# A change to a kernel

A Trainium2 kernel in raw Bass. Each change is traced through the code before it is run; then its result is given, and at the end why.

## The inputs

From the reference program:

~~~python
D_MODEL = 1024
BATCH = 1
SEQ = 512
DEPTH = 2
GRID_W = 64
CTX_LEN = 256
HEAD_DIM = 64
NA_HEADS = 6
NA_DIM = NA_HEADS * HEAD_DIM
NA_ROWS = 8
NA_COLS = 16
NA_QBLOCK = 16
NA_KSPAN = 32
HG_HEADS = 6
HG_DK = 64
HG_DV = 64
HG_DIM = HG_HEADS * HG_DV
HG_CHUNK = 64
CONV_DIM = 256
CONV_WIDTH = 3
MIX_DIM = NA_DIM + HG_DIM + CONV_DIM
N_EXPERTS = 16
EXPERT_DIM = 512
EC_CAPACITY_FACTOR = 2
ROPE_BASE = 10000.0
NORM_EPS = 1e-6
N_MOD = 6
N_A_LAYERS = DEPTH // 2
N_B_LAYERS = DEPTH - N_A_LAYERS
A_HEADS = D_MODEL // (2 * HEAD_DIM)
A_VDIM = 2 * HEAD_DIM
A_QK_WIDTH = A_HEADS * 2 * HEAD_DIM
A_V_WIDTH = A_HEADS * A_VDIM
B_HEADS = D_MODEL // HEAD_DIM
B_WIDTH = B_HEADS * HEAD_DIM
FFN_HIDDEN = 256 * ((8 * D_MODEL // 3 + 255) // 256)
BLOCK_Q = 128
NUM_BUCKETS = 32
MAX_DISTANCE = 128
N_MOD_2 = 9
EPS = 1e-6
_drawn_inputs = setup_inputs
def setup_inputs(seed=0):
    out = dict(first_inputs(seed))
    for name, value in second_inputs(seed + 1).items():
        if name != "x":
            out[name + "_2"] = value
    return out
def setup_inputs(seed=0):
    import zlib
    import numpy as np
    out = dict(_drawn_inputs(seed))
    spreads = {}
    factors = {'na_q_norm': 8.0,
     'na_k_norm': 8.0,
     'na_rpb': 6.395,
     'hg_norm': 3.269,
     'norm_g_2': 7.381,
     'a_lambda_2': 37.638,
     'a_subln_g_2': 25.517,
     'kv_ada_b_2': 7.976,
     'kv_norm_g_2': 8.0,
     'final_g_2': 8.079}
    for name, (base, spread) in spreads.items():
        noise = np.random.default_rng([zlib.crc32(name.encode()), seed]).standard_normal(out[name].shape)
        drawn = base * np.exp(spread * noise) if base else spread * noise
        out[name] = jnp.asarray(drawn.astype(out[name].dtype))
    for name, factor in factors.items():
        out[name] = (out[name] * factor).astype(out[name].dtype)
    return out
~~~

## The kernel

This version passes the check below. Parts that the changes do not touch are left out, as marked.

~~~python
from contextlib import ExitStack
import numpy as np
import concourse.bass as bass
from concourse import mybir
F32 = mybir.dt.float32
I32 = mybir.dt.int32
U32 = mybir.dt.uint32
F32R = mybir.dt.float32r
ALU = mybir.AluOpType
ACT = mybir.ActivationFunctionType
AX = mybir.AxisListType.X
P = 128
# ... lines 13 to 15 left out
NTOK = NLAT + NCTX
# ... lines 17 to 20 left out
GRID_W, NA_ROWS, NA_COLS = 64, 8, 16
RPB_R, RPB_C = 2 * NA_ROWS - 1, 2 * NA_COLS - 1
# ... lines 23 to 26 left out
CAP_LAT, CAP_CTX = 2 * NLAT // N_EXP, 2 * NCTX // N_EXP
# ... lines 28 to 32 left out
N_BUCKETS, MAX_DIST = 32, 128
EPS = 1e-6
NEG = -1e30
SLOTS = 8
TILE = KT * P
# ... lines 38 to 40 left out
PT = {}
# ... lines 42 to 44 left out
T_Q, T_K, T_HQ, T_F, T_G = PT[Q0], PT[K0], PT[HQ0], PT[FF0], PT[G0]
N_PT = len(PT)
TT = NTOK // P
NA_DIM = NA_HEADS * DH
def param_columns():
    at, col = {}, 0
# ... lines 51 to 55 left out
        at[name] = col
# ... lines 57 to 60 left out
    at, col = {}, 0
    for name, n in [("ident", P), ("ones", P), ("blk", P), ("iota", NLAT), ("ctx0", 1),
                    ("causal", P), ("masks", 2 * P), ("eps", 1), ("eps12", 1)]:
        at[name] = col
# ... lines 65 to 97 left out
    at = (r + 1 - up) * RPB_C + np.clip(kc - qc + NA_COLS - 1, 0, RPB_C - 1)
# ... lines 99 to 101 left out
def bucket_onehot():
    rel = 2 * P - 1 - np.arange(REL_W)
    n = np.maximum(rel, 0)
    half = N_BUCKETS // 2
# ... lines 106 to 135 left out
        self.sem = ctx.enter_context(nc.semaphore(name))
        self.count = 0
    def reserve(self, n):
        base = self.count
        self.count += n
        return base
def build(nc, wtile, wmod, wshift, conds, params, consts, rope, onehot, biases, x_in, out, dbg=None, dbg_name="X", upto=99, limit=10 ** 9):
    with ExitStack() as ctx:
# ... lines 144 to 149 left out
        X = sb_split("X", KT * NTOK)
        H = sb_split("H", 8192)
        ring = sb_split("ring", SLOTS * TILE)
        PB = sb_split("PB", 23552)
        par = sb("par", N_PARAM)
        con = sb("con", N_CONST)
        modc = sb("modc", 2 * 72 + 36)
        modn = sb("modn", 2 * 72)
        mods, cur = (modc, modn), [0]
        coef = sb("coef", 64)
# ... lines 160 to 182 left out
        act_step, dve_step, pool_step = sig("act_step"), sig("dve_step"), sig("pool_step")
# ... lines 184 to 225 left out
        expo_ready, decay_ready, cell_ready = sig("expo_ready"), sig("decay_ready"), sig("cell_ready")
        prod_ready, hid_split = sig("prod_ready"), sig("hid_split")
        gate_log, gate_low, gate_key, gate_sig = sig("gate_log"), sig("gate_low"), sig("gate_key"), sig("gate_sig")
        gate_bound, gate_full, scan_ready = sig("gate_bound"), sig("gate_full"), sig("scan_ready")
# ... lines 230 to 235 left out
        pt = lambda i, a=0, b=NTOK: PB[:, i * NTOK + a:i * NTOK + b]
# ... lines 237 to 273 left out
        V = lambda eng, ins: chain(eng, dve_step, ins)
        A = lambda eng, ins: chain(eng, act_step, ins)
# ... lines 276 to 322 left out
        def add_bias(eng, which, width, col, n, bias):
            for w in range(width):
                at = mods[which][:, 72 * w + col:72 * w + col + n]
# ... lines 326 to 412 left out
        class LoadedSquares:
# ... lines 414 to 450 left out
            def add(self, eng, k):
# ... lines 452 to 481 left out
        class Squares:
# ... lines 483 to 506 left out
            def one(self, eng, k, w):
# ... lines 508 to 540 left out
        def norm_modulate(weight, shift, scale, with_ctx, squares, split=None, temp=None, saved=None, weights=None, flowing=True, loads=None, emitted=None):
# ... lines 542 to 546 left out
            at = temp if split else (lambda k, a, b: Hv[:, k, a:b])
# ... lines 548 to 550 left out
            def vec(eng):
# ... lines 552 to 561 left out
                for k in range(KT):
                    for a, b, w in parts:
                        by = coef[:, 8 * w + k:8 * w + k + 1] if shift is not None else weight[:, k:k + 1]
# ... lines 565 to 621 left out
        def weight_parts(g0, n, high=lambda j: small_R[:, (j % 2) * TILE:(j % 2 + 1) * TILE], ahead=2, settled=None):
            low = lambda g: ring_R[:, (g % SLOTS) * TILE:(g % SLOTS + 1) * TILE]
# ... lines 624 to 631 left out
            def split_low(eng, j):
                eng.wait_ge(high_ready.sem, hi0 + j + 1)
                nc.vector.tensor_tensor(low(g0 + j), slot(g0 + j), high(j).bitcast(F32), ALU.subtract).then_inc(low_ready.sem, 1)
# ... lines 635 to 644 left out
        def project(name, first, n, src, dest, with_ctx, scale=1.0, weights=None, normed=None, beside=None, form=None, loads=None, needs=None, inside=None, more=0, early=None):
# ... lines 646 to 675 left out
            def sca(eng):
                for j in range(0 if weights else 2):
                    split_high(eng, j)
                for j in range(n):
# ... lines 680 to 684 left out
                    func, by = form(j)
# ... lines 686 to 845 left out
        class InputTiles:
# ... lines 847 to 869 left out
            def sca(self, eng, j):
# ... lines 871 to 879 left out
                nc.scalar.activation(work[:, 0:end], work[:, 0:end], ACT.Exp, scale=-0.5).then_inc(head_root.sem, 1)
            def squares(self, eng, j):
# ... lines 882 to 889 left out
                if i >= 2:
                    eng.wait_ge(head_scaled.sem, self.b_sc + i - 1)
                if self.l == 0 and i == 1:
                    eng.wait_ge(rel_saved.sem, 16)
                nc.scalar.activation(self.work(i)[:, 0:end], pt(tile, 0, end), ACT.Square).then_inc(head_squared.sem, 1)
            def vec(self, eng, j):
# ... lines 896 to 903 left out
                nc.vector.scalar_tensor_tensor(pt(tile, 0, end), pt(tile, 0, end), weight, self.work(i)[:, 0:end], ALU.mult, ALU.mult).then_inc(head_scaled.sem, 1)
# ... lines 905 to 930 left out
            def fetch(self, eng):
                eng.wait_ge(head_scaled.sem, self.b_sc + self.n)
# ... lines 933 to 950 left out
            def move(self, eng):
                for p in range(1, NA_TILES):
                    eng.dma_start(BT[p], biases[self.l, :, p * BIAS_PAIR:(p + 1) * BIAS_PAIR]).then_inc(bias_loaded[p].sem, 16)
                    if p == 1:
                        end = self.end
                        if self.l == 0:
                            eng.wait_ge(rel_saved.sem, 16)
                            eng.dma_start(rel_rows, rel_once.broadcast_to([A_HEADS, P, REL_W])).then_inc(rel_spread.sem, 16)
# ... lines 959 to 963 left out
        def attention(units, S, ET, stats, sc_sets, odd_on_act=False, outputs=None):
            n = len(units)
            NS = len(sc_sets)
            B = lambda s, k=n: s.reserve(k)
            n_pre = [sum(units[x]["pre_a"] is not None for x in range(u)) for u in range(n + 1)]
            b_sr, b_tk, b_cs = B(scores_ready), B(scores_taken), B(ctx_scaled, n_pre[n])
            b_mx, b_ex, b_or, b_oc = B(max_ready), B(exp_ready), B(out_ready), B(out_copied)
# ... lines 971 to 979 left out
            b_rc, b_sc = B(recip_ready), B(scale_copied, n_t[n])
            scale = lambda u: small[:, u % 2 * P:(u % 2 + 1) * P]
# ... lines 982 to 985 left out
            def ten(eng):
# ... lines 987 to 996 left out
                def turn(u):
                    eng.wait_ge(exp_ready.sem, b_ex + u + 1)
# ... lines 999 to 1036 left out
            def sca(eng):
# ... lines 1038 to 1054 left out
                def copy_scale(u):
                    if u >= 0 and turned[u]:
# ... lines 1057 to 1059 left out
                        nc.scalar.copy(scale(u), ob(u)[:, P:2 * P]).then_inc(scale_copied.sem, 1)
# ... lines 1061 to 1080 left out
            def vec(eng):
# ... lines 1082 to 1096 left out
                for u in range(n + 2):
                    if 1 <= u <= n:
                        eng.wait_ge(exp_ready.sem, b_ex + u)
# ... lines 1100 to 1109 left out
                    if u >= 2:
# ... lines 1111 to 1113 left out
                        if turned[x]:
                            eng.wait_ge(scale_copied.sem, b_sc + n_t[x] + 1)
# ... lines 1116 to 1130 left out
        def neighbourhood(l):
            units = []
            for pair in range(NA_TILES):
                for j in range(NLAT // P):
                    halves = [slice(64 * o, 64 * o + 64) for o in range(2)]
                    q = lambda r, j=j, pair=pair: PB[r, (T_Q + pair) * NTOK + j * P:(T_Q + pair) * NTOK + (j + 1) * P]
                    kk = lambda r, a, b, pair=pair: PB[r, (T_K + pair) * NTOK + a:(T_K + pair) * NTOK + b]
# ... lines 1138 to 1142 left out
                    units.append(dict(
                        nk=NTOK, width=DH,
                        qk=[(o, 0, NLAT, q(r), kk(r, 0, NLAT)) for o, r in enumerate(halves)]
                        + [(2 + o, 0, NCTX, q(r), kk(r, NLAT, NTOK)) for o, r in enumerate(halves)],
                        pre=pre, pre_a=lambda eng, S, bs: nc.scalar.activation(S[:, :, NLAT:NTOK], two_banks(bs[2:], NCTX), ACT.Copy, scale=DH ** -0.5),
# ... lines 1148 to 1162 left out
        def recurrence(l, need_ctx, moved, reload):
            KK = PB[:, 0:6 * NTOK]
            ZZ = PB[:, T_F * NTOK:(T_F + 6) * NTOK]
            one = cn("ones", 0, 1)
            lbcol = lambda c: lbc[:, c:c + 1]
            lbneg = lambda c: lbc[:, 6 + c:7 + c]
# ... lines 1169 to 1174 stand in the diff
            carry = X[:, 2 * NTOK:3 * NTOK]
            WS = [[PB[:, 6 * NTOK:9 * NTOK]] + [PB[:, (9 + b) * NTOK:(10 + b) * NTOK] for b in range(3)],
                  [PB[:, N_PT * NTOK:(N_PT + 3) * NTOK]] + [H[:, KT * NTOK + b * NTOK:KT * NTOK + (b + 1) * NTOK] for b in range(2)] + [small[:, 0:NTOK]]]
            levels = lambda c: [WS[c % 2][0][:, n * NTOK:(n + 1) * NTOK] for n in range(3)]
            padded = lambda c: spare[:, (c % 2) * NTOK:(c % 2 + 1) * NTOK]
            qd, kd = (lambda c: WS[c % 2][1]), (lambda c: WS[c % 2][2])
            qs = lambda c: WS[c % 2][3] if cells[c][0] else zz(c)
            ks = lambda c: zz(c) if cells[c][0] else WS[c % 2][3]
# ... lines 1183 to 1185 left out
            decay = lambda d, i, c: modc[:, 144 + (3 * d + i) * TT + c:145 + (3 * d + i) * TT + c]
            halves = (64, 32, 16)
            by = lambda ap, n: ap.rearrange("p (c t) -> p c t", t=n)
            side = lambda ap, m, z: by(ap, 2 * halves[m])[:, :, z * halves[m]:(z + 1) * halves[m]]
            order = [[4, 5, 0, 1, 2, 3], [5, 4, 3, 2, 1, 0]]
            units = [(c, v, order[d][v], d, i) for c, (d, i) in enumerate(cells) for v in range(NC)]
            n = len(units)
            wanted = [need_ctx or ch < NLAT // P for _, _, ch, _, _ in units]
            leads = [v < NC - 1 for _, v, _, _, _ in units]
            upto_w = [sum(wanted[:u]) for u in range(n + 1)]
# ... lines 1196 to 1205 stand in the diff
            heads = token_parts(need_ctx)
            b_hs, b_hm, b_hr, b_ht = head_squared.reserve(3), head_summed.reserve(3 * len(heads)), head_read.reserve(3 * len(heads)), head_root.reserve(3)
            last_tok = heads[-1][1]
            HEAD_SQUARE = {(4, 2): 0, (5, 1): 1}
# ... lines 1210 to 1213 left out
            pair_of = lambda x, a: psum[:, 1024 * (x % 2):1024 * (x % 2) + 1024].rearrange("p (o t) -> p o t", o=2)[:, :, a:a + P]
            outb = lambda u: bank[5]
            acc = lambda u: sacc[upto_w[u] % 2]
            keysT = lambda u: kT[upto_l[u] % 2]
# ... lines 1218 to 1225 stand in the diff
                            eng.wait_ge(probs_ready.sem, b_pr + x - 1)
                        if d and x - nw // 2 in (0, 1):
                            eng.wait_ge(between_cleared.sem, b_cl + x - nw // 2 + 1)
                        t0 = ch * P
                        for m, half in enumerate(halves):
                            lv = levels(c)[m]
                            keys = padded(c) if m == 2 else lv
                            for base in range(0, P, 2 * half):
                                kb, qb = base + half * d, base + half * (1 - d)
                                row, rows = (kb, half) if m < 2 else (base, 2 * half)
                                for o in range(2):
                                    r = slice(64 * o, 64 * o + 64)
                                    nc.tensor.matmul(between(u, o)[row:row + rows, qb:qb + half], keys[r, t0 + row:t0 + row + rows],
                                                     lv[r, t0 + qb:t0 + qb + half], start=True, stop=True)
                    if leads[u]:
# ... lines 1241 to 1243 left out
                        nc.tensor.transpose(bank[4][:, 0:P], ks(c)[:, tok(u)], ident).then_inc(probsT_ready.sem, 1)
                    if wanted[u]:
                        for o in range(2):
                            r = slice(64 * o, 64 * o + 64)
                            mm = nc.tensor.matmul(within(u, o), kd(c)[r, tok(u)], qd(c)[r, tok(u)], start=True, stop=True)
# ... lines 1249 to 1261 left out
                def output(u):
# ... lines 1263 to 1274 left out
                    for o in range(2 if v else 0):
                        r = slice(64 * o, 64 * o + 64)
                        mm = nc.tensor.matmul(outb(u)[r, 0:P], state[v % 2][r, :], qs(c)[r, tok(u)], start=False, stop=True)
                    mm.then_inc(out_ready.sem, 1)
                def head_sum(i, w):
# ... lines 1280 to 1285 left out
                    nc.tensor.matmul(bank[7][:, 0:b - a], blk, pt(i, a, b), start=True, stop=True).then_inc(head_summed.sem, 1)
# ... lines 1287 to 1293 left out
                        scores(u + 1)
                        contribution(u + 1)
                    output(u)
# ... lines 1297 to 1336 stand in the diff
                        eng.wait_ge(probsT_ready.sem, b_kt + x + 1)
                        if x >= 2:
                            eng.wait_ge(sums_ready.sem, b_su + x - 1)
# ... lines 1340 to 1352 left out
                def head_square(i):
                    eng.wait_ge(out_copied.sem, b_oc + upto_w[(4 + i) * NC])
                    nc.scalar.activation(pt(i, 0, last_tok), Hv[:, 3 + i, 0:last_tok], ACT.Square).then_inc(head_squared.sem, 1)
                def head_log(i, w):
# ... lines 1357 to 1359 left out
                    nc.scalar.activation(pt(i, a, b), bank[7][:, 0:b - a], ACT.Ln, bias=cn("eps", 0, 1), scale=1.0 / DH).then_inc(head_read.sem, 1)
                    if w == len(heads) - 1:
                        eng.wait_ge(head_read.sem, b_hr + x + 1)
                        nc.scalar.activation(pt(i, 0, last_tok), pt(i, 0, last_tok), ACT.Exp, scale=-0.5).then_inc(head_root.sem, 1)
# ... lines 1364 to 1406 stand in the diff
                        head_square(HEAD_SQUARE[c, v])
                    if (c, v) in HEAD_SUM and HEAD_SUM[c, v][1] < len(heads):
                        head_log(*HEAD_SUM[c, v])
                head_square(2)
# ... lines 1411 to 1459 stand in the diff
                    x, d = upto_w[u], units[u][3]
                    eng.wait_ge(between_copied.sem, b_bc + x + 1)
                    mask = cn("masks", d * P, (d + 1) * P).bitcast(I32).unsqueeze(1).broadcast_to([P, 2, P])
# ... lines 1463 to 1465 left out
                def take(u):
                    c, v, ch, d, i = units[u]
                    if wanted[u] and d:
                        eng.wait_ge(out_ready.sem, b_or + upto_w[u] + 1)
                        dst = Hv[:, 3 + i, tok(u)]
                        nc.vector.tensor_tensor(dst, dst, outb(u)[:, 0:P], ALU.add).then_inc(out_copied.sem, 1)
                def advance(u):
# ... lines 1473 to 1480 left out
                    else:
                        eng.wait_ge(state_ready.sem, b_st + upto_l[u])
                        ins = nc.vector.scalar_tensor_tensor(state[(v + 1) % 2], state[v % 2], decay(d, i, ch), bank[6][:, 0:DH], ALU.mult, ALU.add)
                    ins.then_inc(state_ready.sem, 1)
                def head_apply(i):
                    eng.wait_ge(head_root.sem, b_ht + i + 1)
                    tile = Hv[:, 3 + i, 0:last_tok]
                    V(eng, nc.vector.scalar_tensor_tensor(tile, tile, pr("hgn", l), pt(i, 0, last_tok), ALU.mult, ALU.mult))
                    nc.vector.tensor_tensor(tile, tile, pt(T_G + i, 0, last_tok), ALU.mult)
# ... lines 1490 to 1493 left out
                V(eng, nc.vector.memset(carry, 1.0))
                V(eng, nc.vector.memset(by(carry, P)[:, :, 0:1], 0.0))
                low_log(0)
                if l:
                    bounds(0)
                running(0)
                for m in range(3):
                    level_shift(0, m)
# ... lines 1502 to 1545 stand in the diff
                head_apply(2)
            stage(tensor=ten, scalar=sca, vector=vec)
        def experts(l, with_ctx, b_no):
            parts = token_parts(with_ctx)
            ntt = TT if with_ctx else NLAT // P
            ROWS = CAP_LAT + CAP_CTX
# ... lines 1552 to 1561 left out
            HT = PB[:, 16384:16384 + TT * D].rearrange("p (t n) -> p t n", t=TT)
# ... lines 1563 to 1566 left out
            aff = PB[:, 0:TT * N_EXP].rearrange("p (t e) -> p t e", t=TT)
            red = PB[:, 96:96 + TT]
# ... lines 1569 to 1589 left out
            b_lg, b_sh, b_ex, b_af, b_at = (z.reserve(1) for z in (logits_ready, shift_ready, exp_ready, aff_ready, affT_ready))
# ... lines 1591 to 1606 left out
            def ten(eng):
# ... lines 1608 to 1613 left out
                def token_rows(u):
                    t, half = divmod(u, 2)
# ... lines 1616 to 1643 left out
                def gate_up(e):
                    eng.wait_ge(gath_copied.sem, b_gc + e + 1)
                    for s in range(2):
                        for q in range(4):
                            for w_part, x_parts in passes(eng, gate_tile(e) + 4 * s + q):
                                low = len(x_parts) == 1
# ... lines 1650 to 1659 left out
                def down(e):
# ... lines 1661 to 1663 left out
                    for f in range(4):
                        for w_part, x_parts in passes(eng, down_tile(e) + f):
                            low = len(x_parts) == 1
# ... lines 1667 to 1709 left out
            def sca(eng):
                eng.wait_ge(shift_ready.sem, b_sh + 1)
                nc.scalar.activation(aff[:, 0:ntt, :], aff[:, 0:ntt, :], ACT.Exp).then_inc(exp_ready.sem, 1)
                for u in range(n_tok):
                    t, half = divmod(u, 2)
                    eng.wait_ge(tok_ready.sem, b_tk + u + 1)
                    nc.scalar.copy(HT[:, t, 512 * half:512 * half + 512], bank[tok_bank[u % 4]][:, :]).then_inc(tok_copied.sem, 1)
# ... lines 1717 to 1721 left out
                def put(e):
# ... lines 1723 to 1725 left out
                    for s in range(2):
                        ins = nc.scalar.activation(OUTL[r, e // 2, 512 * s:512 * s + 512], bank[6 + s][0:CAP_LAT, :], ACT.Copy, scale=gate_of[0:CAP_LAT, e:e + 1])
                        if with_ctx:
                            ins = nc.scalar.activation(OUTC[rc, e // 4, 512 * s:512 * s + 512], bank[6 + s][CAP_LAT:ROWS, :], ACT.Copy,
                                                       scale=gate_of[CAP_LAT:ROWS, e:e + 1])
# ... lines 1731 to 1759 left out
            def vec(eng):
                eng.wait_ge(logits_ready.sem, b_lg + 1)
                V(eng, nc.vector.tensor_reduce(red[:, 0:ntt], logits, AX, ALU.max))
                nc.vector.tensor_tensor(aff[:, 0:ntt, :], logits, per_row(red[:, 0:ntt]), ALU.subtract).then_inc(shift_ready.sem, 1)
                nc.vector.memset(work[:, :], -1.0)
                eng.wait_ge(exp_ready.sem, b_ex + 1)
# ... lines 1766 to 1778 left out
                nc.vector.tensor_scalar(token, where, con[0:CTX0 + N_EXP, CCOL["ctx0"]:CCOL["ctx0"] + 1], None, ALU.add).then_inc(pick_ready.sem, 1)
# ... lines 1780 to 1801 left out
                for e in range(N_EXP):
# ... lines 1803 to 1817 left out
                    nc.vector.tensor_tensor(HIDT[1][:, :, 0:M], turned, HIDT[0][:, :, 0:M].bitcast(F32), ALU.subtract).then_inc(hidT_copied.sem, 1)
                for g in range(PAIRS):
                    eng.wait_ge(mix_high.sem, b_mh + g + 1)
                    nc.vector.tensor_tensor(OUTL_R[:, g, :], OUTL[:, g, :], high[g % AHEAD].bitcast(F32), ALU.subtract).then_inc(mix_low.sem, 1)
                for g in range(n_mix - PAIRS):
                    eng.wait_ge(mix_high.sem, b_mh + PAIRS + g + 1)
                    nc.vector.tensor_tensor(OUTC_R[:, g, :], OUTC[:, g, :], OUTC_H[:, g, :].bitcast(F32), ALU.subtract).then_inc(mix_low.sem, 1)
                for i, (a, b, w) in enumerate(parts):
                    for k in range(KT):
                        eng.wait_ge(out_ready.sem, b_mo + KT * i + k + 1)
                        nc.vector.scalar_tensor_tensor(Xv[:, k, a:b], bank[mix_bank[k]][:, 0:b - a], mcol(w, 40 + k),
                                                       Xv[:, k, a:b], ALU.mult, ALU.add).then_inc(out_copied.sem, 1)
# ... lines 1830 to 1846 left out
        def swiglu(l, s, gate, weights, normed, squares, beside=None, freed=None):
# ... lines 1848 to 1857 left out
            def ten(eng):
# ... lines 1859 to 1871 left out
                for j in range(KT):
                    if j >= 2:
                        eng.wait_ge(dve_freed.sem, fv2 + j - 1)
                    for z in range(FT_TILES):
                        for w_part, x_parts in passes(eng, n_in + FT_TILES * j + z):
                            last = len(x_parts) == 1
                            for k in range(min(KT, FT - KT * z)):
                                kk = z * KT + k
# ... lines 1880 to 1897 left out
            def vec(eng):
                for p in range(FT):
# ... lines 1900 to 1911 left out
                    nc.vector.tensor_tensor(hid(1, p), SGF[p % 2], hid(0, p).bitcast(F32), ALU.subtract).then_inc(hid_split.sem, 1)
                def out(j):
                    eng.wait_ge(tile_used, tile_out(j))
                    nc.vector.scalar_tensor_tensor(Xv[:, j, 0:NLAT], bank[4 + j % 2][:, :], coef[:, 16 + j:17 + j], Xv[:, j, 0:NLAT],
                                                   ALU.mult, ALU.add).then_inc(dve_freed.sem, 1)
# ... lines 1917 to 1944 left out
        def differential(weights, normed, taken):
# ... lines 1946 to 1949 left out
            for h in range(A_HEADS):
                for j in range(4):
                    nk = (j + 1) * P
                    far = max(0, nk - 2 * P)
                    def pre(eng, S, bs, h=h, nk=nk, far=far):
# ... lines 1955 to 1958 left out
                        bias = BT2[:, h, 2 * P - (nk - far):2 * P].unsqueeze(1).broadcast_to([P, 2, nk - far])
# ... lines 1960 to 1968 left out
            GROUPS = A_HEADS // 2
            col = lambda z, g, n=8: rb[:, 128 + 40 * g + 8 * z:128 + 40 * g + 8 * z + n]
            b_ob, b_sq = out_bounded.reserve(A_HEADS), out_squared.reserve(A_HEADS)
            b_sc, b_ln, b_sd = out_scale.reserve(GROUPS), root_ready.reserve(GROUPS), out_scaled.reserve(GROUPS)
# ... lines 1973 to 1988 left out
            def roots(eng, g):
                eng.wait_ge(out_scale.sem, b_sc + g + 1)
                nc.scalar.activation(col(2, g), col(2, g), ACT.Ln, bias=cn("eps12", 0, 1), scale=1.0 / P)
                A(eng, nc.scalar.activation(col(3, g), col(3, g), ACT.Ln))
                nc.scalar.activation(col(2, g, 16), col(2, g, 16), ACT.Exp, scale=-0.5).then_inc(root_ready.sem, 1)
# ... lines 1994 to 2009 left out
            def bounds(eng, g):
                eng.wait_ge(out_squared.sem, b_sq + 2 * g + 2)
                nc.vector.tensor_scalar(col(1, g), col(0, g), 2.0 ** 116, (1.0 - LAMBDA_INIT) * 2.0 ** -6, ALU.is_lt, ALU.mult)
                nc.vector.tensor_scalar(col(2, g), col(0, g), BIG, None, ALU.min)
                nc.vector.tensor_scalar(col(3, g), col(0, g), 1.0 / BIG, 1.0, ALU.mult, ALU.max).then_inc(out_scale.sem, 1)
# ... lines 2015 to 2033 left out
        class Forget:
            high, low = PB_R[:, 20480:20656], PB_R[:, 20736:20912]
# ... lines 2036 to 2045 left out
            def vec(eng, j):
                if j == 4:
                    eng.wait_ge(forget_high.sem, 1)
                    nc.vector.tensor_tensor(Forget.low, pr("fgate_w", 0, 176), Forget.high.bitcast(F32), ALU.subtract).then_inc(forget_low.sem, 1)
# ... lines 2050 to 2058 left out
            def magnitude(eng):
                eng.wait_ge(forget_summed.sem, 1)
                V(eng, nc.vector.tensor_scalar(Forget.z, bank[7][0:B_HEADS, :], par[0:B_HEADS, PCOL["fgate_b"]:PCOL["fgate_b"] + 1], None, ALU.add))
                nc.vector.scalar_tensor_tensor(Forget.t1, Forget.z, -1.0, Forget.z, ALU.mult, ALU.min).then_inc(forget_taken.sem, 1)
            def logarithm(eng):
                eng.wait_ge(forget_taken.sem, 1)
                A(eng, nc.scalar.activation(Forget.t1, Forget.t1, ACT.Exp))
                nc.scalar.activation(Forget.t1, Forget.t1, ACT.Ln, bias=con[0:B_HEADS, CCOL["ones"]:CCOL["ones"] + 1]).then_inc(forget_log.sem, 1)
            def running(eng):
                eng.wait_ge(forget_log.sem, 1)
                V(eng, nc.vector.scalar_tensor_tensor(Forget.t1, Forget.z, 0.0, Forget.t1, ALU.min, ALU.subtract))
                V(eng, nc.vector.tensor_tensor_scan(Forget.t2, con[0:B_HEADS, CCOL["ones"]:CCOL["ones"] + 1].broadcast_to([B_HEADS, NLAT]), Forget.t1, 0.0, ALU.mult, ALU.add))
                nc.vector.tensor_scalar(Forget.z, Forget.t2, -1.0, None, ALU.mult).then_inc(forget_ready.sem, 1)
# ... lines 2072 to 2117 left out
        for l in range(DEPTH):
# ... lines 2119 to 2137 left out
            def dest(cols):
                def at(j, w):
# ... lines 2140 to 2233 left out
    ins = [np.concatenate([row_tiles(g), row_tiles(u)]) for g, u in zip(gate, up)]
# ... lines 2235 to 2264 left out
    for name, key in [("norm1", "norm1_w"), ("norm2", "norm2_w"), ("b_mod", "b_mod"),
                      ("lb", "hg_lb_logits"), ("conv", "conv_w"), ("ada_b", "ada_b_2"), ("norm_g", "norm_g_2"), ("kv_b", "kv_ada_b_2"),
                      ("kv_g", "kv_norm_g_2"), ("final_g", "final_g_2"), ("subln", "a_subln_g_2")]:
        put(name, columns(a[key]))
    for name, key in [("qn", "na_q_norm"), ("kn", "na_k_norm"), ("hgn", "hg_norm")]:
# ... lines 2270 to 2290 left out
~~~

## The check

Each version is built for the chip and then run in the instruction-level simulator with its race detector on. The run must end, and the outputs must be finite and agree with the reference within bounds. A version can fail by a data race, a semaphore race, a deadlock, NaN or inf, wrong values, a read of memory that it has not written, or a refusal by the build. The simulator fills memory that was never written with NaN and refuses most reads of bytes that still belong to an earlier tile. The race detector takes semaphore waits and drains, with what follows from them, as order. Queue order serves between TensorE's matmuls and transposes, except in the row-tile case below; on another engine it does not order a compute instruction's write after an earlier compute instruction's read, whatever the distance. It also counts as data races, when nothing orders them, two engines on one PSUM bank and 32-partition quadrant, reads included; two matmuls from different row tiles of one tiling mode into one bank and quadrant; and two Pool instructions in which different Q7 cores both read or both write the same 16 partitions, the cores being counted from each operand's start partition. A wait on an engine's compute instruction covers its earlier compute instructions. Most reads of SBUF or PSUM bytes last written under another tensor's name are refused, padding included.

## Change 1, to the kernel above

~~~diff
--- before.py
+++ after.py
@@ -1169,6 +1169,12 @@
             NC = TT
             cells = [(d, i) for d in range(2) for i in range(3)]
             NCELL = len(cells)
+            pieces = [(0, 4 * P, 6 * P), (0, 0, 4 * P)] + [(c, 0, NTOK) for c in range(1, NCELL)]
+            NPIECE = len(pieces)
+            of = lambda k: pieces[k][0]
+            piece = lambda tile, k: tile[:, pieces[k][1]:pieces[k][2]]
+            query = lambda k: piece(pt(T_HQ + cells[of(k)][1]), k)
+            chunks = lambda k: range(pieces[k][1] // P, pieces[k][2] // P)
             kk = lambda c: KK[:, c * NTOK:(c + 1) * NTOK]
             zz = lambda c: ZZ[:, c * NTOK:(c + 1) * NTOK]
             lf = lambda c: X[:, (c % 2) * NTOK:(c % 2 + 1) * NTOK]
@@ -1196,10 +1202,10 @@
             upto_l = [sum(leads[:u]) for u in range(n + 1)]
             tok = lambda u: slice(units[u][2] * P, (units[u][2] + 1) * P)
             nw, nl = sum(wanted), sum(leads)
-            b_gl, b_gw, b_gk, b_sc = (z.reserve(NCELL) for z in (gate_log, gate_low, gate_key, scan_ready))
-            b_gs = gate_sig.reserve(NCELL)
-            b_gb, b_gf = (z.reserve(NCELL) for z in (gate_bound, gate_full)) if l else (0, 0)
-            b_ex, b_de, b_ce = expo_ready.reserve(4 * NCELL), decay_ready.reserve(5 * NCELL), cell_ready.reserve(NCELL)
+            b_gl, b_gw, b_gk, b_sc = (z.reserve(NPIECE) for z in (gate_log, gate_low, gate_key, scan_ready))
+            b_gs = gate_sig.reserve(NPIECE)
+            b_gb, b_gf = (z.reserve(NPIECE) for z in (gate_bound, gate_full)) if l else (0, 0)
+            b_ex, b_de, b_ce = expo_ready.reserve(4 * NPIECE), decay_ready.reserve(5 * NPIECE), cell_ready.reserve(NPIECE)
             b_sr, b_bc, b_pr, b_or, b_oc = (z.reserve(nw) for z in (scores_ready, between_copied, probs_ready, out_ready, out_copied))
             b_kt, b_kc, b_su, b_st = (z.reserve(nl) for z in (probsT_ready, probsT_copied, sums_ready, state_ready))
             b_cl = between_cleared.reserve(2)
@@ -1218,8 +1224,10 @@
             def ten(eng):
                 def scores(u):
                     c, v, ch, d, i = units[u]
-                    if v == 0:
-                        eng.wait_ge(cell_ready.sem, b_ce + c + 1)
+                    if (c, v) == (0, 0):
+                        eng.wait_ge(cell_ready.sem, b_ce + 1)
+                    if (c, v) == (0, 2) or c and v == 0:
+                        eng.wait_ge(cell_ready.sem, b_ce + c + 2)
                     if wanted[u]:
                         x = upto_w[u]
                         if x >= 2:
@@ -1297,40 +1305,50 @@
                 for w in range(len(heads)):
                     head_sum(2, w)
             def sca(eng):
-                def magnitude(c):
-                    A(eng, nc.scalar.activation(kk(c), zz(c), ACT.Abs))
-                    nc.scalar.activation(kk(c), kk(c), ACT.Exp, scale=-1.0).then_inc(act_step.sem, 1)
+                def magnitude(k):
+                    key, raw = piece(kk(of(k)), k), piece(zz(of(k)), k)
+                    A(eng, nc.scalar.activation(key, raw, ACT.Abs))
+                    nc.scalar.activation(key, key, ACT.Exp, scale=-1.0).then_inc(act_step.sem, 1)
                     act_step.reserve(1)
                     return act_step.count
-                def logarithm(c, at):
+                def logarithm(k, at):
+                    key = piece(kk(of(k)), k)
                     eng.wait_ge(act_step.sem, at)
-                    nc.scalar.activation(kk(c), kk(c), ACT.Ln, bias=one).then_inc(gate_log.sem, 1)
-                def complement(c):
-                    eng.wait_ge(gate_key.sem, b_gk + c + 1)
+                    nc.scalar.activation(key, key, ACT.Ln, bias=one).then_inc(gate_log.sem, 1)
+                def complement(k):
+                    key, low = piece(kk(of(k)), k), piece(lf(of(k)), k)
+                    eng.wait_ge(gate_key.sem, b_gk + k + 1)
                     if l:
-                        nc.scalar.activation(lf(c), lf(c), ACT.Exp)
-                    nc.scalar.activation(kk(c), kk(c), ACT.Exp, scale=-1.0).then_inc(gate_sig.sem, 1)
-                def bounded(c):
-                    eng.wait_ge(gate_bound.sem, b_gb + c + 1)
-                    nc.scalar.activation(lf(c), lf(c), ACT.Ln).then_inc(gate_full.sem, 1)
-                def level_decay(c, m):
+                        nc.scalar.activation(low, low, ACT.Exp)
+                    nc.scalar.activation(key, key, ACT.Exp, scale=-1.0).then_inc(gate_sig.sem, 1)
+                def bounded(k):
+                    low = piece(lf(of(k)), k)
+                    eng.wait_ge(gate_bound.sem, b_gb + k + 1)
+                    nc.scalar.activation(low, low, ACT.Ln).then_inc(gate_full.sem, 1)
+                def level_decay(k, m):
+                    c = of(k)
                     d = cells[c][0]
-                    lv = levels(c)[m]
-                    eng.wait_ge(expo_ready.sem, b_ex + 4 * c + m + 1)
+                    lv = piece(levels(c)[m], k)
+                    wide = piece(padded(c), k) if m == 2 else lv
+                    eng.wait_ge(expo_ready.sem, b_ex + 4 * k + m + 1)
                     nc.scalar.activation(side(lv, m, 1 - d), side(lv, m, 1 - d), ACT.Exp)
-                    nc.scalar.activation(side(padded(c) if m == 2 else lv, m, d), side(lv, m, d), ACT.Exp, scale=-1.0).then_inc(decay_ready.sem, 1)
-                def near_decay(c):
-                    eng.wait_ge(expo_ready.sem, b_ex + 4 * c + 4)
-                    nc.scalar.activation(kd(c), qd(c), ACT.Exp, scale=-1.0)
-                    nc.scalar.activation(qd(c), qd(c), ACT.Exp).then_inc(decay_ready.sem, 1)
-                def far_decay(c):
+                    nc.scalar.activation(side(wide, m, d), side(lv, m, d), ACT.Exp, scale=-1.0).then_inc(decay_ready.sem, 1)
+                def near_decay(k):
+                    q, key = piece(qd(of(k)), k), piece(kd(of(k)), k)
+                    eng.wait_ge(expo_ready.sem, b_ex + 4 * k + 4)
+                    nc.scalar.activation(key, q, ACT.Exp, scale=-1.0)
+                    nc.scalar.activation(q, q, ACT.Exp).then_inc(decay_ready.sem, 1)
+                def far_decay(k):
+                    c = of(k)
                     d = cells[c][0]
-                    nc.scalar.activation(modc[:, 144 + c * TT:144 + (c + 1) * TT], coef[:, c * TT:(c + 1) * TT], ACT.Exp)
-                    for t in range(TT):
+                    ends = slice(c * TT + chunks(k)[0], c * TT + chunks(k)[-1] + 1)
+                    nc.scalar.activation(modc[:, 144 + ends.start:144 + ends.stop], coef[:, ends], ACT.Exp)
+                    for t in chunks(k):
                         cols = slice(t * P, (t + 1) * P)
                         ins = nc.scalar.activation(WS[c % 2][3][:, cols], zz(c)[:, cols], ACT.Exp, bias=coef[:, c * TT + t:c * TT + t + 1], scale=1.0 if d else -1.0)
                     A(eng, ins)
-                    nc.scalar.activation(zz(c), zz(c), ACT.Exp, scale=-1.0 if d else 1.0).then_inc(decay_ready.sem, 1)
+                    scan = piece(zz(c), k)
+                    nc.scalar.activation(scan, scan, ACT.Exp, scale=-1.0 if d else 1.0).then_inc(decay_ready.sem, 1)
                 def keys(u):
                     if leads[u]:
                         x = upto_l[u]
@@ -1364,43 +1382,57 @@
                 nc.scalar.preload_act_table_set(LOG_EXP)
                 eng.wait_ge(conv_moved.sem, moved)
                 logarithm(0, magnitude(0))
+                logarithm(1, magnitude(1))
                 complement(0)
                 if l:
                     bounded(0)
-                logarithm(1, magnitude(1))
                 for m in range(3):
                     level_decay(0, m)
                 near_decay(0)
-                far_decay(0)
                 complement(1)
                 if l:
                     bounded(1)
+                far_decay(0)
+                begun = magnitude(2)
                 keys(0)
                 copy_between(0)
                 for u in range(n):
                     c, v = units[u][0:2]
-                    near, far = c + 1 < NCELL, c + 2 < NCELL
+                    near, far, third = c + 1 < NCELL, c + 2 < NCELL, c + 3 < NCELL
+                    k = c + 2
                     if u:
                         take(u - 1)
                     if u + 1 < n:
                         keys(u + 1)
                         copy_between(u + 1)
-                    if v == 0 and near:
-                        level_decay(c + 1, 0)
-                        level_decay(c + 1, 1)
-                    if v == 1 and near:
-                        level_decay(c + 1, 2)
-                        near_decay(c + 1)
-                        if far:
-                            begun = magnitude(c + 2)
-                    if v == 2 and near:
-                        far_decay(c + 1)
-                        if far:
-                            logarithm(c + 2, begun)
-                    if v == (3 if l else 5) and far:
-                        complement(c + 2)
-                    if v == 4 and far and l:
-                        bounded(c + 2)
+                    if (c, v) == (0, 0):
+                        for m in range(3):
+                            level_decay(1, m)
+                        near_decay(1)
+                        logarithm(2, begun)
+                    if (c, v) == (0, 1):
+                        far_decay(1)
+                        complement(2)
+                        if l:
+                            bounded(2)
+                    if (c, v) == (0, 2):
+                        begun = magnitude(3)
+                    if v == (2 if c == 0 else 0) and near:
+                        level_decay(k, 0)
+                        level_decay(k, 1)
+                    if v == (3 if c == 0 else 1) and near:
+                        level_decay(k, 2)
+                        near_decay(k)
+                    if (c, v) == (0, 3):
+                        logarithm(3, begun)
+                    if v == (4 if c == 0 else 2) and near:
+                        far_decay(k)
+                    if v == (4 if c == 0 else 3) and far:
+                        complement(k + 1)
+                    if v == (5 if c == 0 else 4) and far and l:
+                        bounded(k + 1)
+                    if v == 5 and third:
+                        logarithm(k + 2, magnitude(k + 2))
                     if (c, v) == (4, 5):
                         reload(eng)
                     if (c, v) in HEAD_SQUARE:
@@ -1411,49 +1443,63 @@
                 for w in range(len(heads)):
                     head_log(2, w)
             def vec(eng):
-                def low_log(c):
-                    eng.wait_ge(gate_log.sem, b_gl + c + 1)
-                    V(eng, nc.vector.scalar_tensor_tensor(lf(c), zz(c), 0.0, kk(c), ALU.min, ALU.subtract))
-                    nc.vector.tensor_tensor(kk(c), zz(c), lf(c), ALU.subtract).then_inc(gate_key.sem, 1)
-                def bounds(c):
-                    eng.wait_ge(gate_sig.sem, b_gs + c + 1)
-                    nc.vector.tensor_scalar(kk(c), kk(c), lbneg(c), None, ALU.mult)
-                    nc.vector.tensor_scalar(lf(c), lf(c), lbneg(c), lbcol(c), ALU.mult, ALU.add).then_inc(gate_bound.sem, 1)
-                def running(c):
+                def low_log(k):
+                    key, raw, low = (piece(tile(of(k)), k) for tile in (kk, zz, lf))
+                    eng.wait_ge(gate_log.sem, b_gl + k + 1)
+                    V(eng, nc.vector.scalar_tensor_tensor(low, raw, 0.0, key, ALU.min, ALU.subtract))
+                    nc.vector.tensor_tensor(key, raw, low, ALU.subtract).then_inc(gate_key.sem, 1)
+                def bounds(k):
+                    c = of(k)
+                    key, low = piece(kk(c), k), piece(lf(c), k)
+                    eng.wait_ge(gate_sig.sem, b_gs + k + 1)
+                    nc.vector.tensor_scalar(key, key, lbneg(c), None, ALU.mult)
+                    nc.vector.tensor_scalar(low, low, lbneg(c), lbcol(c), ALU.mult, ALU.add).then_inc(gate_bound.sem, 1)
+                def running(k):
+                    c = of(k)
+                    scan, low = piece(zz(c), k), piece(lf(c), k)
                     if l:
-                        eng.wait_ge(gate_full.sem, b_gf + c + 1)
-                    eng.wait_ge(gate_key.sem, b_gk + c + 1)
-                    V(eng, nc.vector.tensor_tensor_scan(zz(c), carry, lf(c), 0.0, ALU.mult, ALU.add))
-                    ins = nc.vector.tensor_copy(coef[:, c * TT:(c + 1) * TT], zz(c)[:, P - 1:NTOK:P])
+                        eng.wait_ge(gate_full.sem, b_gf + k + 1)
+                    eng.wait_ge(gate_key.sem, b_gk + k + 1)
+                    V(eng, nc.vector.tensor_tensor_scan(scan, piece(carry, k), low, 0.0, ALU.mult, ALU.add))
+                    ins = nc.vector.tensor_copy(coef[:, c * TT + chunks(k)[0]:c * TT + chunks(k)[-1] + 1], scan[:, P - 1::P])
                     if cells[c][0]:
                         V(eng, ins)
-                        V(eng, nc.vector.tensor_tensor(zz(c), lf(c), zz(c), ALU.subtract))
-                def level_shift(c, m):
+                        V(eng, nc.vector.tensor_tensor(scan, low, scan, ALU.subtract))
+                def level_shift(k, m):
+                    c = of(k)
                     d, half = cells[c][0], halves[m]
-                    v = by(zz(c), 2 * half)
-                    ref = v[:, :, half - 1 + d:half + d].broadcast_to([P, NTOK // (2 * half), 2 * half])
-                    nc.vector.tensor_tensor(by(levels(c)[m], 2 * half), v, ref, ALU.subtract).then_inc(expo_ready.sem, 1)
-                def near_shift(c):
-                    v = by(zz(c), 16)
-                    V(eng, nc.vector.tensor_tensor(by(qd(c), 16), v, v[:, :, 8:9].broadcast_to([P, NTOK // 16, 16]), ALU.subtract))
-                    nc.vector.tensor_scalar(qd(c), qd(c), 85.0, -85.0, ALU.min, ALU.max).then_inc(expo_ready.sem, 1)
+                    v = by(piece(zz(c), k), 2 * half)
+                    ref = v[:, :, half - 1 + d:half + d].broadcast_to([P, v.shape[1], 2 * half])
+                    nc.vector.tensor_tensor(by(piece(levels(c)[m], k), 2 * half), v, ref, ALU.subtract).then_inc(expo_ready.sem, 1)
+                def near_shift(k):
+                    c = of(k)
+                    v, q = by(piece(zz(c), k), 16), piece(qd(c), k)
+                    V(eng, nc.vector.tensor_tensor(by(q, 16), v, v[:, :, 8:9].broadcast_to([P, v.shape[1], 16]), ALU.subtract))
+                    nc.vector.tensor_scalar(q, q, 85.0, -85.0, ALU.min, ALU.max).then_inc(expo_ready.sem, 1)
                 def pad(c):
                     nc.vector.memset(side(padded(c), 2, 1 - cells[c][0]), 0.0)
-                def level_product(c, m):
-                    d, i = cells[c]
-                    lv = levels(c)[m]
-                    k_side = side(padded(c) if m == 2 else lv, m, d)
-                    eng.wait_ge(decay_ready.sem, b_de + 5 * c + m + 1)
-                    nc.vector.tensor_tensor(side(lv, m, 1 - d), side(lv, m, 1 - d), side(pt(T_HQ + i), m, 1 - d), ALU.mult)
-                    nc.vector.tensor_tensor(k_side, k_side, side(kk(c), m, d), ALU.mult)
-                def near_product(c):
-                    eng.wait_ge(decay_ready.sem, b_de + 5 * c + 4)
-                    nc.vector.tensor_tensor(qd(c), qd(c), pt(T_HQ + cells[c][1]), ALU.mult)
-                    nc.vector.tensor_tensor(kd(c), kd(c), kk(c), ALU.mult)
-                def far_product(c):
-                    eng.wait_ge(decay_ready.sem, b_de + 5 * c + 5)
-                    nc.vector.tensor_tensor(qs(c), qs(c), pt(T_HQ + cells[c][1]), ALU.mult)
-                    nc.vector.tensor_tensor(ks(c), ks(c), kk(c), ALU.mult).then_inc(cell_ready.sem, 1)
+                def level_product(k, m):
+                    c = of(k)
+                    d = cells[c][0]
+                    lv = piece(levels(c)[m], k)
+                    k_side = side(piece(padded(c), k) if m == 2 else lv, m, d)
+                    if m == 0:
+                        eng.wait_ge(gate_sig.sem, b_gs + k + 1)
+                    eng.wait_ge(decay_ready.sem, b_de + 5 * k + m + 1)
+                    nc.vector.tensor_tensor(side(lv, m, 1 - d), side(lv, m, 1 - d), side(query(k), m, 1 - d), ALU.mult)
+                    nc.vector.tensor_tensor(k_side, k_side, side(piece(kk(c), k), m, d), ALU.mult)
+                def near_product(k):
+                    c = of(k)
+                    q, key = piece(qd(c), k), piece(kd(c), k)
+                    eng.wait_ge(decay_ready.sem, b_de + 5 * k + 4)
+                    nc.vector.tensor_tensor(q, q, query(k), ALU.mult)
+                    nc.vector.tensor_tensor(key, key, piece(kk(c), k), ALU.mult)
+                def far_product(k):
+                    c = of(k)
+                    q, key = piece(qs(c), k), piece(ks(c), k)
+                    eng.wait_ge(decay_ready.sem, b_de + 5 * k + 5)
+                    nc.vector.tensor_tensor(q, q, query(k), ALU.mult)
+                    nc.vector.tensor_tensor(key, key, piece(kk(c), k), ALU.mult).then_inc(cell_ready.sem, 1)
                 def masked(u):
                     if not wanted[u]:
                         return
@@ -1502,44 +1548,55 @@
                 near_shift(0)
                 low_log(1)
                 for m in range(3):
-                    if m == 0:
-                        eng.wait_ge(gate_sig.sem, b_gs + 1)
                     level_product(0, m)
                 near_product(0)
-                far_product(0)
                 if l:
                     bounds(1)
                 running(1)
+                far_product(0)
                 for u in range(n):
                     c, v = units[u][0:2]
                     near, far = c + 1 < NCELL, c + 2 < NCELL
+                    k = c + 2
                     masked(u)
                     if u:
                         take(u - 1)
                     advance(u)
-                    if v == 0 and near:
+                    if (c, v) == (0, 0):
+                        for m in range(3):
+                            level_shift(1, m)
+                        near_shift(1)
+                        low_log(2)
+                    if (c, v) == (0, 1):
+                        for m in range(3):
+                            level_product(1, m)
+                        near_product(1)
+                        if l:
+                            bounds(2)
+                        far_product(1)
+                    if (c, v) == (0, 2):
+                        running(2)
+                    if v == (2 if c == 0 else 0) and near:
                         if cells[c + 1][0] and not cells[c - 1][0]:
                             pad(c + 1)
-                        level_shift(c + 1, 0)
-                        level_shift(c + 1, 1)
-                    if v == 1 and near:
-                        level_shift(c + 1, 2)
-                        near_shift(c + 1)
-                    if v == 2 and near:
-                        eng.wait_ge(gate_sig.sem, b_gs + c + 2)
-                        level_product(c + 1, 0)
-                        level_product(c + 1, 1)
-                    if v == 3 and near:
-                        level_product(c + 1, 2)
-                        near_product(c + 1)
-                    if v == (3 if l else 4) and far:
-                        low_log(c + 2)
-                    if v == 4 and near:
-                        far_product(c + 1)
+                        for m in range(3):
+                            level_shift(k, m)
+                    if v == (3 if c == 0 else 1) and near:
+                        near_shift(k)
+                        level_product(k, 0)
+                    if v == (4 if c == 0 else 2) and far:
+                        low_log(k + 1)
+                    if v == (4 if c == 0 else 2) and near:
+                        level_product(k, 1)
+                    if v == (4 if c == 0 else 3) and near:
+                        level_product(k, 2)
+                        near_product(k)
+                    if v == (5 if c == 0 else 4) and near:
                         if far and l:
-                            bounds(c + 2)
+                            bounds(k + 1)
+                        far_product(k)
                     if v == 5 and far:
-                        running(c + 2)
+                        running(k + 1)
                     if (c, v) in HEAD_APPLY:
                         head_apply(HEAD_APPLY[c, v])
                 take(n - 1)
~~~

### Trace

1. Hunks in order.
   - Setup: `pieces` splits cell 0 into piece 0 (tokens 512..768, chunks 4 and 5) and piece 1 (tokens 0..512, chunks 0..3). Cells 1..5 become pieces 2..6, so NPIECE = 7. New helpers are `of`, `piece`, `query` and `chunks`.
   - Reserves: gate_log, gate_low, gate_key, scan_ready, gate_sig, gate_bound and gate_full take 7 each; expo_ready takes 28, decay_ready 35 and cell_ready 7.
   - TensorE `scores`: cell_ready is awaited at (0,0) for 1, at (0,2) for 2, and at (c,0) for c + 2.
   - ScalarE helpers: they act on pieces of kk, zz, lf, levels, padded, qd, kd, WS[..][3], and on the coef and modc columns.
   - ScalarE schedule: new prologue order and new placement in the u loop.
   - VectorE helpers: the same slicing, with the gate_sig wait moved inside `level_product` for m == 0.
   - VectorE schedule: new prologue and new loop placement.

2. Shapes and indices of the pieces. `scan[:, P - 1::P]` gives 2 columns for piece 0, 4 for piece 1 and 6 for a full cell. The targets are coef columns 4..5, 0..3 and c*6..c*6+5, so the counts match. `v.shape[1]` is 256/128 = 2 for piece 0 at m = 0, and 256/16 = 16 in `near_shift`. Every piece starts on a multiple of 128, so `side` and `by` divide evenly. `carry` is 0 at each chunk start, so scanning a piece alone gives the chunk sums of the whole. The operands stay in SBUF on the engines that used them before.

3. Prologue, ScalarE against VectorE: can it close a cycle? ScalarE runs `logarithm(0, ...)` and `logarithm(1, ...)` (gate_log 1, 2), and `complement(0)` waits gate_key 1 from `low_log(0)`. For l, `bounded(0)` waits gate_bound 1, which `bounds(0)` gives after gate_sig 1. The three `level_decay(0, m)` wait expo 1..3, and `near_decay(0)` waits expo 4 from `near_shift(0)`. `complement(1)` waits gate_key 2 from `low_log(1)`, which VectorE runs straight after `near_shift(0)`. VectorE's products of piece 0 need decay 1..4, issued before `complement(1)`. `bounds(1)` needs gate_sig 2, `running(1)` needs gate_full 2 from `bounded(1)`, and `far_product(0)` needs decay 5 from `far_decay(0)`. Each signal is issued ahead of anything that depends on it, so the prologue ends with cell_ready = 1.

4. Does `running(1)` race with `far_decay(0)`, now that they overlap? `running(1)` writes zz(0) tokens 0..512 and coef columns 0..3. `far_decay(0)` reads and writes zz(0) tokens 512..768 and reads coef columns 4..5. They are disjoint. coef 4..5 came from `running(0)`, which precedes the expo_ready 4 instruction that ScalarE has awaited. ScalarE's reads of zz piece 1 in `magnitude(1)` precede gate_log 2, awaited in `low_log(1)`. No race here.

5. lf(2) is lf(0), since `c % 2` is 0 for both. `low_log(2)` writes it at u = 0. The scan of `running(1)` read it, and that scan is wrapped in `V(eng, ...)`, whose dve_step is awaited; ScalarE's writes of lf piece 1 are covered by gate_full 2 for l. That reuse is ordered.

6. Loop trip u = 0, (c,v) = (0,0). TensorE's `scores(0)` passes with cell_ready 1. ScalarE's `keys(0)` is met by the transpose of scores(0). Inside the trip, `keys(1)` waits probsT_ready 2. `scores(1)` is (0,1) and carries no cell_ready wait, which suits chunk 5 lying in piece 0. ScalarE then issues three `level_decay(1, m)` and `near_decay(1)`, taking decay_ready from 5 to 9, and `logarithm(2, begun)`. VectorE supplies expo 5..8 and `low_log(2)` at the same trip. This trip passes.

7. Trip u = 1, (c,v) = (0,1), on TensorE: its loop body calls `scores(u + 1)`, so `scores(2)` comes next. Unit 2 is (0,2), chunk 0, and meets
   `if (c, v) == (0, 2) or c and v == 0: eng.wait_ge(cell_ready.sem, b_ce + c + 2)`, that is cell_ready ≥ b_ce + 2. The transpose with `.then_inc(probsT_ready.sem, 1)` for unit 2 stands behind this wait in the same function. Who gives the second cell_ready? `far_product(0)` gave the first; the next is `far_product(1)`, placed on VectorE under `if (c, v) == (0, 1)`. It waits `decay_ready.sem, b_de + 5 * k + 5` = b_de + 10.

8. Who gives the tenth decay_ready? Nine are out after u = 0. The tenth is the last instruction of `far_decay(1)`, which ScalarE issues under its own `if (c, v) == (0, 1)`. What stands ahead of it in that trip? First `take(u - 1)`, then
   `if u + 1 < n: keys(u + 1); copy_between(u + 1)`. So `keys(2)` is issued first. leads[2] is true (v = 2 < 5) and upto_l[2] = 2, so it executes `eng.wait_ge(probsT_ready.sem, b_kt + x + 1)` with target b_kt + 3. Only units 0 and 1 have been transposed, so the count stands at b_kt + 2.

9. The chain closed:
   - ScalarE in `keys(2)` waits for TensorE's unit-2 transpose.
   - TensorE in `scores(2)` waits for VectorE's `far_product(1)`.
   - VectorE in `far_product(1)` waits for ScalarE's `far_decay(1)`, which is behind `keys(2)` on ScalarE.

   Could ScalarE pass its own wait? The Trainium skill's tensor-engine page states that ACT and DVE queues are strict FIFO, and the wait is in ScalarE's stream, so no. Could leads or wanted remove a link? `leads` depends only on v, and the scores wait stands outside `if wanted[u]`, so both layers have the cycle. Could VectorE stop sooner? Even if it did, `far_product(1)` would still lack decay 10.

10. The later placement, for comparison. For c ≥ 1, `far_decay(k)` comes at v = 2 and `far_product(k)` at v = 4, while `keys` of the next cell comes only at v = 5. For c = 0, piece 2 has `far_decay` at v = 4, before `keys(6)` at v = 5, and `far_product(2)` at v = 5. That VectorE call waits only for already issued ScalarE work, and `scores(6)` can then proceed. The one crossing is at the boundary between pieces 0 and 1, where `far_decay(1)` sits one trip too late.

11. Could the passing form have held the same cycle? It had no wait at (0,2): all of cell 0 was finished before the loop. The wait and its late producer are both new.

12. Weighing. No earlier race was found in the prologue or in trip 0; the code left out between the printed parts cannot add a cell_ready or decay_ready increment to these helpers' counts without disturbing the targets. The three-engine cycle is certain on every schedule, at unit 2 of the first recurrence. The forecast is a hang.

Verdict before the run: it deadlocks (chance of passing: 3 in 100).

### Result

The version deadlocked.

~~~text
DeadlockException: Deadlock detected!
simulate(): machine quiescent with 10 timeline(s) still parked — deadlock:
  Core 0: DVE waits for ACT, ACT waits for PE, PE waits for DVE.
  The program has branches, so an instruction said to be still to come may never run.
  Core 0: DVE is stuck at I-5449 (TensorTensor, kernel.py:1501): decay_ready (Sem229) is 9 and must be >= 10. ACT I-4989 (Activation, kernel.py:1351) would add 1, but comes 9 instructions after I-4978, where ACT is stuck; 60 more instructions would add to it.
  Core 0: ACT is stuck at I-4978 (EventSemaphore, just before kernel.py:1358): probsT_ready (Sem130) is 32 and must be >= 33. PE I-3931 (Matmult, kernel.py:1252) would add 1, but comes 15 instructions after I-3915, where PE is stuck; 145 more instructions would add to it.
  Core 0: PE is stuck at I-3915 (EventSemaphore, just before kernel.py:1246): cell_ready (Sem230) is 1 and must be >= 2. DVE I-5450 (TensorTensor, kernel.py:1502) would add 1, but comes 1 instruction after I-5449, where DVE is stuck; 12 more instructions would add to it.
  Core 0: SP is stuck at I-35041 (FusedRegOps, just before kernel.py:312): tile_used (Sem108) is 32 and must be >=
~~~

## Trying a fix

Step 9 found this ring: decay_ready 9 of 10 is far_decay(1), probsT_ready 32 of 33 (base 30) is keys(2), cell_ready 1 of 2 is scores(2). far_decay(1) must precede keys(2). With l set, bounds(2) before far_product(1) repeats the slip: complement(2) follows keys(2).

~~~diff
--- before.py
+++ after.py
@@ -1411,6 +1411,6 @@
                         near_decay(1)
                         logarithm(2, begun)
+                        far_decay(1)
                     if (c, v) == (0, 1):
-                        far_decay(1)
                         complement(2)
                         if l:
@@ -1572,7 +1572,7 @@
                             level_product(1, m)
                         near_product(1)
+                        far_product(1)
                         if l:
                             bounds(2)
-                        far_product(1)
                     if (c, v) == (0, 2):
                         running(2)
~~~

The tenth decay_ready now comes in trip 0, after near_decay(1) has awaited near_shift(1), so zz and coef are settled. far_product(1) then needs nothing behind keys(2) in either layer, and bounds(2) still precedes running(2). All counts and their order stay as they were. The remaining risk is a race or another ordering fault in the later trips, which the hang hid; the printed waits show none. Chance of passing: 84 in 100.

The patched version passed the check.

The run confirms that moving one ScalarE call and swapping two VectorE calls lets the check finish in order; the patched version was not run on a chip. It cures the fault: no wait is added or dropped, and the split stays. It gives up having `far_decay(1)` in trip 1, behind `keys(2)`. The swap of `bounds(2)` and `far_product(1)` was not run alone; issuing `complement(2)` ahead of `keys(2)` would be another way to open the ring through `bounds(2)`.

## Why change 1 failed

The deciding rule comes from the code's waits plus in-order streams: what a wait needs must be reachable without passing an instruction that waits, through other engines, on that wait. Before the change, unit (0,2) had no completion wait, since the whole of cell 0 was finished before the loop, so nothing in trip 1 had to feed TensorE's next scores.

With `l` set, moving `far_decay(1)` alone would leave a second ring by the same rule, through `gate_sig` in `bounds(2)`; it is read from the code, as no run showed it.

The Trainium skill's tensor-engine page calls ACT and DVE strict FIFO, and its page on debugging hangs names unsatisfiable semaphore waits as a cause, so a chip would hang too (not run).

The trace in hindsight. The forecast was right. Steps 7 to 9 decided it: the blocked `scores(2)`, `far_product(1)` and `keys(2)` are the three ends in the message. The result settles that this cycle is met in the first recurrence, since the decay and cell counts carry no earlier base. It leaves step 9's claim for both layers unrun; with `l` set, `bounds(2)` would hold VectorE ahead of `far_product(1)`, which that step allowed for without naming it as a ring of its own. Step 5 takes a piece for a cell: `low_log(2)` works on piece 2, which is cell 1, so at u = 0 it writes `lf(1)`. The reuse of `lf(0)` is by cell 2, piece 3, in `low_log(3)` at (0,4). This does not touch the ring. Step 12 leans on left-out code when it says that it "cannot add a cell_ready or decay_ready increment". Step 10's later placement is borne out by the patched version, which keeps it and passes.

To carry over. When one completion wait is split and the later half is awaited inside a software-pipelined loop, check that every engine issues that half's producers before its own next-unit wait on the engine that will block, and that nothing put ahead of them waits for work behind that next-unit wait.
